# A change to a kernel

A Trainium2 kernel in Tile for eight cores. Each change is traced through the code before it is run; then its result is given, and at the end why.

## The inputs

From the reference program:

~~~python
D_MODEL = 1024
BATCH = 1
SEQ = 2048
DEPTH = 1
GRID_W = 64
CTX_LEN = 256
D_MIX = D_MODEL
D_ATTN = D_MIX // 2
D_POOL = D_MIX - D_ATTN
MLA_HEADS = 4
QK_NOPE_DIM = 128
QK_ROPE_DIM = 64
QK_HEAD_DIM = QK_NOPE_DIM + QK_ROPE_DIM
V_HEAD_DIM = D_ATTN // MLA_HEADS
Q_LORA_RANK = 256
KV_LORA_RANK = 128
ROPE_AXIS_DIM = QK_ROPE_DIM // 2
ROPE_BASE = 10000.0
POOL_WINDOWS = (2, 4, 8, 16)
POOL_GROUPS = len(POOL_WINDOWS)
POOL_GROUP_DIM = D_POOL // POOL_GROUPS
Q_BLOCK = 128
NORM_EPS = 1e-6
OFF_CQ = 0
OFF_CKV = OFF_CQ + Q_LORA_RANK
OFF_KR = OFF_CKV + KV_LORA_RANK
OFF_GA = OFF_KR + QK_ROPE_DIM
OFF_PIN = OFF_GA + D_ATTN
OFF_GP = OFF_PIN + D_POOL
D_IN_PROJ = OFF_GP + D_POOL
kernel_name = "hymba_mla_pool_adaln_prefix"
_drawn_inputs = setup_float32
def setup_float32(seed: int = 0) -> dict:
    key = jax.random.key(0)
    ks = jax.random.split(key, 20)
    f32 = jnp.float32
    nrm = lambda k, shape, s: jax.random.normal(k, shape, f32) * s
    return {
        "x": nrm(ks[0], (BATCH, SEQ, D_MODEL), 1.0),
        "c": nrm(ks[1], (BATCH, D_MODEL), 1.0),
        "ctx": nrm(ks[2], (BATCH, CTX_LEN, D_MODEL), 1.0),
        "c_ctx": nrm(ks[3], (D_MODEL,), 1.0),
        "w_mod": nrm(ks[4], (DEPTH, D_MODEL, 3 * D_MODEL), 0.5 * D_MODEL ** -0.5),
        "b_mod": nrm(ks[5], (DEPTH, 3 * D_MODEL), 0.02),
        "norm_g": 1.0 + nrm(ks[6], (DEPTH, D_MODEL), 0.1),
        "w_in": nrm(ks[7], (DEPTH, D_MODEL, D_IN_PROJ), D_MODEL ** -0.5),
        "q_lora_g": 1.0 + nrm(ks[8], (DEPTH, Q_LORA_RANK), 0.1),
        "w_uq": nrm(ks[9], (DEPTH, Q_LORA_RANK, MLA_HEADS * QK_HEAD_DIM), Q_LORA_RANK ** -0.5),
        "kv_lora_g": 1.0 + nrm(ks[10], (DEPTH, KV_LORA_RANK), 0.1),
        "w_ukv": nrm(ks[11], (DEPTH, KV_LORA_RANK, MLA_HEADS * (QK_NOPE_DIM + V_HEAD_DIM)), KV_LORA_RANK ** -0.5),
        "q_norm_g": 1.0 + nrm(ks[12], (DEPTH, QK_HEAD_DIM), 0.1),
        "k_norm_g": 1.0 + nrm(ks[13], (DEPTH, QK_HEAD_DIM), 0.1),
        "w_pool": nrm(ks[14], (DEPTH, POOL_GROUPS, POOL_GROUP_DIM, POOL_GROUP_DIM), POOL_GROUP_DIM ** -0.5),
        "pool_scale": 1.0 + nrm(ks[15], (DEPTH, D_POOL), 0.1),
        "w_out": nrm(ks[16], (DEPTH, D_MIX, D_MODEL), D_MIX ** -0.5),
    }
def setup_float32(seed=0):
    import zlib
    import numpy as np
    out = dict(_drawn_inputs(seed))
    spreads = {}
    factors = {'ctx': 8.0,
     'c_ctx': 8.0,
     'b_mod': 5.518,
     'norm_g': 2.944,
     'q_lora_g': 8.0,
     'w_uq': 4.885,
     'kv_lora_g': 8.0,
     'q_norm_g': 8.0,
     'k_norm_g': 8.0,
     'pool_scale': 4.402}
    for name, (base, spread) in spreads.items():
        noise = np.random.default_rng([zlib.crc32(name.encode()), seed]).standard_normal(out[name].shape)
        drawn = base * np.exp(spread * noise) if base else spread * noise
        out[name] = __import__('jax').numpy.asarray(drawn.astype(out[name].dtype))
    for name, factor in factors.items():
        out[name] = (out[name] * factor).astype(out[name].dtype)
    return out
def setup_inputs():
    return {k: jnp.asarray(v).astype(jnp.bfloat16) for k, v in setup_float32(0).items()}
~~~

## The kernel

This version passes the check below. Parts that the changes do not touch are left out, as marked.

~~~python
import contextlib
import numpy as np
import concourse.bass as bass
from concourse import mybir
from concourse.libnrt import (
    PhysicalAddress,
    get_dma_mask_from_physical,
    logical_to_physical_core_id,
)
AF = mybir.ActivationFunctionType
ALU = mybir.AluOpType
F32 = mybir.dt.float32
F16 = mybir.dt.float16
BF16 = mybir.dt.bfloat16
AX = mybir.AxisListType
PE, ACT, DVE, POOL, SP = (
    mybir.EngineType.PE,
    mybir.EngineType.Activation,
    mybir.EngineType.DVE,
    mybir.EngineType.Pool,
    mybir.EngineType.SP,
)
EPS = 1e-6
SCALE = 192.0 ** -0.5
GROUPS = [list(range(8))]
O_GA = 448
def input_shard_spec():
    every = ("core_a", "core_b", "hbm")
    return {
        "x": (None, every, None),
        "ctx": (None, every, None),
        "w_mod": (None, None, every),
        "b_mod": (None, every),
    }
def _swap(d):
    return d ^ 16
def _rope_table():
    t = np.arange(2048)
    row, col = (t // 64).astype(np.float32), (t % 64).astype(np.float32)
    inv = (10000.0 ** (-np.arange(16, dtype=np.float32) / 16)).astype(np.float32)
    ar, ac = row[:, None] * inv, col[:, None] * inv
    ang = np.concatenate([ar, ar, ac, ac], axis=-1)
    sign = np.concatenate([-np.ones(16), np.ones(16)] * 2).astype(np.float32)
    cs = np.concatenate([np.cos(ang), np.sin(ang) * sign], axis=-1).astype(np.float32)
    tab = np.zeros((8, 128, 288), np.float32)
    tab[:, :, :256] = cs.reshape(8, 256, 128).transpose(0, 2, 1)
    tab[:, :64, 256:] = 1.0
    return tab
def _const_table():
    t = np.zeros((3, 128, 128), np.float16)
    t[0] = np.eye(128)
    for p in range(128):
        for mm in range(128):
            if p % 64 == mm % 64:
                t[1, p, mm] = 1.0
    for mm in range(64):
        t[2, mm, mm] = 1.0
        t[2, 64 + _swap(mm), 64 + mm] = 1.0
    return np.ascontiguousarray(t.transpose(1, 0, 2))
def _band_tables():
# ... lines 61 to 72 left out
    return np.ascontiguousarray(own.reshape(8, 128, 2048)), np.ascontiguousarray(main[:, 256:])
def _route(arm, rank):
    phys = logical_to_physical_core_id(arm.logical - arm.logical % 8 + rank, arm.node_id_4)
    pa = PhysicalAddress.from_phys(phys, node_id=arm.node_id_4)
    return pa.pnc, pa.rid, get_dma_mask_from_physical(arm.pa.phys, phys)
def _bcast(ap, axis, n):
    a = ap.unsqueeze(axis)
    shape = list(a.shape)
    shape[axis] = n
    return a.broadcast_to(shape)
def kernel(tc, ins, outs):
    nc = tc.nc
    out = outs[0][0]
    x_d, ctx_d = ins["x"][0], ins["ctx"][0]
    w_in_d = ins["w_in"][0].rearrange("(k p) n -> p k n", p=128)
    w_out_d = ins["w_out"][0].rearrange("(k p) n -> p k n", p=128)
# ... lines 89 to 94 left out
    hal_d = nc.dram_tensor("halo_land", [2, 8, 8, 512], F16)
    vctx_d = nc.dram_tensor("vctx_land", [8, 32, 129], F16)
    yg_d = nc.dram_tensor("rows_land", [2, 8, 128, 1024], BF16)
    nc.scalar.preload_act_table_set("natural_log_exp_and_others")
    with contextlib.ExitStack() as top:
        cst = top.enter_context(tc.sbuf_pool(name="const", bufs=1))
        sm = top.enter_context(tc.sbuf_pool(name="small", bufs=4))
        mg = cst.tile([128, 8, 6], F32, name="mg")
        kn_g = cst.tile([128, 8, 256], F16, name="kn_g")
        kr_g = cst.tile([128, 8, 256], F16, name="kr_g")
        kx_g = cst.tile([128, 8, 2, 32], F16, name="kx_g")
        q_g = cst.tile([128, 8, 2, 128], F16, name="q_g")
        v_g = cst.tile([128, 16, 129], F16, name="v_g")
        vx_g = cst.tile([128, 2, 129], F16, name="vx_g")
        o_g = [cst.tile([128, 8, w], F16, name=f"o_g{i}") for i, w in enumerate((64, 32, 32))]
        ygp = [yg_d[0], yg_d[1, :, 0:64], yg_d[1, :, 64:128]]
        land = [mg[:], kn_g[:], kr_g[:], kx_g[:], q_g[:], v_g[:], vctx_d[:, :, :], hal_d[:, :, :, :]]
        land += [o[:] for o in o_g] + [yg_d[:, :, :, :]]
        cc = top.enter_context(tc.collective(replica_groups=GROUPS, shared_outs=land, sems=12))
        s_mod, s_k, s_q, s_v, s_pe = cc.sems[0:5]
        s_o, s_y = cc.sems[5:8], cc.sems[8:12]
        top.enter_context(tc.manual_schedule(engines={PE, ACT, DVE, POOL, SP}))
        q_u = [cst.tile([128, 2, 8, 64], F16, name="q_u0"), cst.tile([128, 2, 2, 8, 32], F16, name="q_u1")]
        o_s = [cst.tile([128, 8, w], F16, name=f"o_s{i}") for i, w in enumerate((64, 32, 32))]
        wk = top.enter_context(tc.sbuf_pool(name="work", bufs=3))
        pro_st = contextlib.ExitStack()
        pro = pro_st.enter_context(tc.sbuf_pool(name="pro", bufs=1))
        pp = pro_st.enter_context(tc.psum_pool(name="psum0", bufs=1))
        def PB(bank, name, dt=F32):
            return pp.tile([128, 512 if dt == F32 else 1024], dt, tag=f"b{bank}", bufs=1, name=name)
        ccv = pro.tile([128, 2, 8], BF16, name="ccv")
        wmod = pro.tile([128, 8, 384], BF16, name="wmod")
        xt = cst.tile([128, 2, 1024], BF16, name="xt")
        con = cst.tile([128, 3, 128], F16, name="con")
        xe = pro.tile([32, 1024], BF16, name="xe")
        bm = pro.tile([1, 384], BF16, name="bm")
        NV = 19
        vec = pro.tile([NV, 128], BF16, name="vec")
        V_NG, V_QL, V_KL, V_PS, V_QN, V_KN, V_QR, V_KR = 0, 8, 10, 11, 15, 16, 17, 18
        wlat = pro.tile([128, 8, 448], BF16, name="wlat")
        wukv = pro.tile([128, 1024], BF16, name="wukv")
        wuq = pro.tile([128, 2, 768], BF16, name="wuq")
        rope = pro.tile([128, 288], F32, name="rope")
        band = cst.tile([128, 2, 4, 256], F16, name="band")
        bandh = cst.tile([16, 4, 256], F16, name="bandh")
        wgate = cst.tile([128, 3, 8, 512], BF16, name="wgate")
        wpool = cst.tile([128, 4, 128], BF16, name="wpool")
        wout = cst.tile([128, 8, 1024], BF16, name="wout")
        def vrow(eng, at, n, src):
            eng.dma_start(out=vec[at : at + n, :], in_=src.rearrange("o (n f) -> (o n) f", f=128))
        nc.scalar.dma_start(out=wmod[:, 0:4, :], in_=w_mod_d[:, 0:4, :])
        nc.scalar.dma_start(out=wmod[:, 4:8, :], in_=w_mod_d[:, 4:8, :])
        nc.sync.dma_start(out=ccv[:, 0, :], in_=ins["c"][0, :].rearrange("(p k) -> p k", p=128))
        nc.sync.dma_start(out=ccv[:, 1, :], in_=ins["c_ctx"][:].rearrange("(p k) -> p k", p=128))
        nc.sync.dma_start(out=bm[:], in_=ins["b_mod"][0:1, :])
        nc.sync.dma_start(out=xt[:, 0, :], in_=x_d[0:128, :])
        nc.sync.dma_start(out=xt[:, 1, :], in_=x_d[128:256, :])
        nc.sync.dma_start(out=xe[:], in_=ctx_d[:, :])
        nc.sync.dma_start(out=con[:], in_=const_d[:, :, :])
        nc.sync.dma_start(out=wlat[:, 0:4, :], in_=w_in_d[:, 0:4, 0:448])
        vrow(nc.gpsimd, V_NG, 8, ins["norm_g"][0:1, :])
        vrow(nc.gpsimd, V_QL, 2, ins["q_lora_g"][0:1, :])
        vrow(nc.gpsimd, V_KL, 1, ins["kv_lora_g"][0:1, :])
        for n_at, r_at, nm_ in ((V_QN, V_QR, "q_norm_g"), (V_KN, V_KR, "k_norm_g")):
            vrow(nc.gpsimd, n_at, 1, ins[nm_][0:1, 0:128])
# ... lines 160 to 165 left out
        ones = cst.tile([128, 512], BF16, name="ones")
        nc.vector.memset(ones[:], 1.0)
        one = ones[:, 0:128]
        half = pro.tile([128, 1], BF16, name="half")
        nc.vector.memset(half[:], 0.5)
        epsc = cst.tile([128, 2], F32, name="epsc")
        nc.vector.memset(epsc[:, 0:1], EPS)
        nc.vector.memset(epsc[:, 1:2], EPS * EPS)
        sqkv = pro.tile([128, 384], BF16, name="sqkv")
        sqkr = pro.tile([128, 384], BF16, name="sqkr")
        sqkc = pro.tile([128, 4, 128], BF16, name="sqkc")
# ... lines 177 to 179 left out
        v_s = pro.tile([128, 4, 2, 2, 129], F16, name="v_s")
        vc_s = pro.tile([32, 4, 2, 129], F16, name="vc_s")
        nc.vector.memset(v_s[:, :, :, :, 128:129], 1.0)
        nc.vector.memset(vc_s[:, :, :, 128:129], 1.0)
        def warm(n):
            pw = PB(7, "pw")
            for _ in range(n):
                nc.tensor.matmul(pw[:], lhsT=one, rhs=ones[:], start=True, stop=True)
        def bulk_gate(j):
            nc.sync.dma_start(out=wgate[:, j], in_=w_in_d[:, :, O_GA + 512 * j : O_GA + 512 * j + 512])
        warm(11)
        ec = pro.tile([128, 16], F32, name="ec")
# ... lines 192 to 194 left out
        sc = pro.tile([128, 8, 2], F16, name="sc")
# ... lines 196 to 207 left out
        m = pro.tile([128, 6], F32, name="m")
        nc.vector.tensor_copy(m[:], pm[:, 0:6])
        n = cc.remote_dma_broadcast_einops(mg[:], m[:], remote_sem=s_mod, repeat="R p f -> S p R f")
        cc.wait_inc(s_mod, n, acquire=[mg[:]])
        nc.gpsimd.tensor_copy(wlat[0:1, 4, 0:1], m[0:1, 0:1])
        nc.sync.dma_start(out=wlat[:, 4:8, :], in_=w_in_d[:, 4:8, 0:448])
# ... lines 214 to 220 left out
        xn = pro.tile([128, 2, 1024], F16, name="xn")
        xen = pro.tile([32, 1024], F16, name="xen")
        ssx = pro.tile([128, 3], F32, name="ssx")
        rx = pro.tile([128, 3], F32, name="rx")
        def rstd(sl, n_):
            nc.scalar.activation(rx[:n_, sl], ssx[:n_, sl], AF.Ln, scale=1.0 / 1024, bias=epsc[:n_, 0:1])
            nc.scalar.activation(rx[:n_, sl], rx[:n_, sl], AF.Exp, scale=-0.5)
# ... lines 228 to 232 left out
        identb = pro.tile([NV, NV], BF16, name="identb")
        nc.vector.tensor_copy(identb[:], ident[0:NV, 0:NV])
        warm(6)
        pv = pp.tile([128, 1024], BF16, tag="b1", bufs=1, name="pv")
        nc.tensor.transpose(pv[:, 0:NV], vec[:], identb[:])
        cols = cst.tile([128, NV], F32, name="cols")
        grc = pro.tile([128, 2], BF16, name="grc")
        amul = pro.tile([128, 8, 2], F32, name="amul")
# ... lines 241 to 257 left out
        gcol = cst.tile([128, 8], F16, name="gcol")
        grow = cst.tile([128, 1024], F16, name="grow")
        nc.gpsimd.tensor_copy(gcol[:], mod[:, 16:24, 0])
        def gate_row(hf):
            pgr = PB((3, 5)[hf], f"pgr{hf}")
            for k in range(4):
                nc.tensor.matmul(
                    pgr[:, 128 * k : 128 * k + 128],
                    lhsT=gcol[:, 4 * hf + k : 4 * hf + k + 1].broadcast_to([128, 128]),
                    rhs=ident,
                    start=True,
                    stop=True,
                )
            return pgr
        wkr = pro.tile([128, 8, 128], BF16, name="wkr")
        wqr = pro.tile([128, 2, 4, 128], BF16, name="wqr")
# ... lines 274 to 290 left out
        gsw = pro.tile([128, 2], F32, name="gsw")
        csq = pro.tile([128, 256], F32, name="csq")
        csk = pro.tile([128, 288], F32, name="csk")
        hT = cst.tile([128, 8, 256], F16, name="hT")
        lkv, lkr, lq = PB(5, "lkv"), PB(6, "lkr"), PB(7, "lq")
        hx = pro.tile([128, 8, 32], F32, name="hx")
        order = (0, 4, 1, 5, 2, 6, 3, 7)
        hc = pro.tile([128, 8, 32], F16, name="hc")
# ... lines 299 to 322 left out
        def lq_mm(j, k0, k1):
            for k in range(k0, k1):
                nc.tensor.matmul(
                    lqs[j][:, 0:256],
                    lhsT=wlat[:, k, 128 * j : 128 * j + 128],
                    rhs=hT[:, k, :],
                    start=(k == 0),
                    stop=(k == 7),
                )
        latq = pro.tile([128, 2, 256], F16, name="latq")
        sqq = pro.tile([128, 2, 256], BF16, name="sqq")
        def lat_q(j):
            nc.vector.tensor_scalar(latq[:, j, :], lqs[j][:, 0:256], cols[:, V_QL + j : V_QL + j + 1], None, op0=ALU.mult)
        def sq_q(j):
            nc.scalar.activation(sqq[:, j, :], lqs[j][:, 0:256], AF.Square, scale=float((0.75 * EPS) ** 0.5))
        ckv_p, kr_p = lkv[:, 0:288], lkr[:, 0:288]
        nc.vector.tensor_scalar(csk[:], rope[:], gsw[:, 1:2], None, op0=ALU.mult)
        latkv = pro.tile([128, 288], F16, name="latkv")
# ... lines 341 to 343 left out
        tk = pro.tile([128, 288], F16, name="tk")
# ... lines 345 to 364 left out
        sqk = pro.tile([128, 4, 256], BF16, name="sqk")
# ... lines 366 to 368 left out
        arg = pro.tile([128, 15], F32, name="arg")
        zz = pro.tile([128, 3], F32, name="zz")
# ... lines 371 to 392 left out
        k4f = pro.tile([128, 4, 256], F32, name="k4f")
        kcs = pro.tile([128, 128], F32, name="kcs")
        krs = pro.tile([128, 288], F32, name="krs")
        r = pro.tile([128, 18], F32, name="r")
        rhi = pro.tile([128, 18], BF16, name="rhi")
        rlo = pro.tile([128, 18], BF16, name="rlo")
# ... lines 399 to 406 left out
        sq_q(1)
        def spread_col(dst, hi, lo, n_):
            for i, c in enumerate((hi, lo)):
                nc.tensor.matmul(dst, lhsT=c.broadcast_to([128, 128]), rhs=ident[:, 0:n_], start=(i == 0), stop=(i == 1))
        qr, qn = [PB(6, "qr0"), None], [None, None]
        sqn = pro.tile([128, 4, 256], BF16, name="sqn")
        sqr = pro.tile([128, 4, 256], BF16, name="sqr")
        def q_mm(dst, wsel, g):
            for h in (2 * g, 2 * g + 1):
                o = 256 * (h % 2)
                for j in range(2):
                    nc.tensor.matmul(dst[:, o : o + 256], lhsT=wsel(j, h), rhs=latq[:, j, :], start=(j == 0), stop=(j == 1))
        q_mm(qr[0], lambda j, h: wqr[:, j, h, :], 0)
        gqk = pro.tile([128, 1], F32, name="gqk")
        qrc = pro.tile([128, 4, 256], F32, name="qrc")
        def rope_q(g):
            hs = slice(2 * g, 2 * g + 2)
            nc.vector.tensor_tensor(
                qrc[:, hs, :], qr[g][:].rearrange("p (h c) -> p h c", h=2), _bcast(csq[:], 1, 2), op=ALU.mult
            )
        pin = cst.tile([128, 2, 512], F16, name="pin")
        halo = cst.tile([16, 512], F16, name="halo")
# ... lines 429 to 457 left out
        kn_s = pro.tile([128, 4, 2, 256], F16, name="kn_s")
        kr_s = pro.tile([128, 4, 2, 256], F16, name="kr_s")
        kx_s = pro.tile([128, 4, 2, 2, 32], F16, name="kx_s")
        krm = pro.tile([128, 288], F32, name="krm")
# ... lines 462 to 469 left out
        def keys_rope(g):
            hs = slice(2 * g, 2 * g + 2)
            bkv = bk[g][:].rearrange("p (h c) -> p h c", h=2)
            nc.vector.tensor_tensor(kr_s[:, hs, 0, :], _bcast(krm[:, 0:256], 1, 2), bkv, op=ALU.mult)
            nc.gpsimd.tensor_copy(kr_s[:, hs, 1, :], kr_s[:, hs, 0, :])
# ... lines 475 to 488 left out
        def pool_in(t, k0, k1):
            if k0 == 0:
                ph[t] = PB((6, 7)[t], f"ph{t}")
            for k in range(k0, k1):
                nc.tensor.matmul(
                    ph[t][:], lhsT=hT[:, k, 128 * t : 128 * t + 128], rhs=wgate[:, 1, k, :], start=(k == 0), stop=(k == 7)
                )
# ... lines 496 to 498 left out
        argq = pro.tile([128, 8], F32, name="argq")
        sql = pro.tile([128, 2], F32, name="sql")
# ... lines 501 to 510 left out
        for dst, src in (
            (kn_g[:], kn_s[:].rearrange("p h t c -> p (h t) c")),
            (kr_g[:], kr_s[:].rearrange("p h t c -> p (h t) c")),
            (kx_g[:].rearrange("p r z c -> p r (z c)"), kx_s[:].rearrange("p h t z c -> p (h t) (z c)")),
        ):
            n += cc.remote_dma_broadcast_einops(dst, src, remote_sem=s_k, rearrange="R p S c -> S p R c")
        cc.wait_inc(s_k, n, acquire=[kn_g[:], kr_g[:], kx_g[:]])
        qnf = pro.tile([128, 4, 256], F32, name="qnf")
        qhi = pro.tile([128, 8], BF16, name="qhi")
        qlo = pro.tile([128, 8], BF16, name="qlo")
# ... lines 521 to 534 left out
        q_s = pro.tile([128, 8, 2, 128], F16, name="q_s")
        qsv = q_s[:].rearrange("p (h t) z (m e) -> p h t z m e", t=2, e=2)
        def perm(ap, t):
            return ap.rearrange("p (h m t e) -> p h m t e", h=2, t=2, e=2)[:, :, :, t, :]
# ... lines 539 to 551 left out
        )
        cc.wait_inc(s_q, n, acquire=[q_g[:]])
        wv = wukv[:].rearrange("p (h s d) -> p h s d", h=4, s=2)[:, :, 1, :]
        for t in range(3):
            n_ = 128 if t < 2 else 32
            pvv = PB((5, 3, 0)[t], f"pvv{t}")
            nc.tensor.matmul(pvv[:n_, :], lhsT=latkv[:, 128 * t : 128 * t + n_], rhs=wv, start=True, stop=True)
            src = pvv[:n_, :].rearrange("p (h d) -> p h d", h=4)
            d0, d1 = (v_s[:, :, 0, t, 0:128], v_s[:, :, 1, t, 0:128]) if t < 2 else (vc_s[:, :, 0, 0:128], vc_s[:, :, 1, 0:128])
            nc.scalar.activation(d0, src, AF.Copy, scale=r[:n_, 12 + t : 13 + t])
            nc.gpsimd.tensor_copy(d1, d0)
        n = cc.remote_dma_broadcast_einops(
            v_g[:].rearrange("p (r a) d -> p r (a d)", r=8),
            v_s[:].rearrange("p h t a d -> p (h t) (a d)"),
            remote_sem=s_v,
            rearrange="R p S c -> S p R c",
        )
        n += cc.remote_dma_broadcast_einops(
            vctx_d[:, :, :], vc_s[:].rearrange("p h t d -> p (h t) d"), remote_sem=s_v, rearrange="R p S c -> S R p c"
        )
        cc.wait_inc(s_v, n, acquire=[v_g[:], vctx_d[:, :, :]])
        nc.sync.dma_start(out=vx_g[:], in_=vctx_d[:, :, :].rearrange("(z r) p d -> (r p) z d", z=2))
        pool_in(0, 6, 8)
        nc.scalar.copy(pin[:, 0, :], ph[0][:])
        pool_in(1, 0, 8)
        nc.scalar.copy(pin[:, 1, :], ph[1][:])
        n = cc.remote_dma_broadcast_einops(hal_d[0], pin[0:8, 0, :], remote_sem=s_pe, repeat="R p f -> S R p f")
        n += cc.remote_dma_broadcast_einops(hal_d[1], pin[120:128, 1, :], remote_sem=s_pe, repeat="R p f -> S R p f")
        cc.wait_inc(s_pe, n, acquire=[hal_d[:, :, :, :]])
        nc.sync.dma_start(out=halo[0:8, :], in_=hal_d[1, bass.ds((pid + 7) % 8, 1)].rearrange("o p f -> (o p) f"))
        nc.sync.dma_start(out=halo[8:16, :], in_=hal_d[0, bass.ds((pid + 1) % 8, 1)].rearrange("o p f -> (o p) f"))
        nc.sync.dma_start(out=wpool[:], in_=ins["w_pool"][0].rearrange("g c d -> c g d"))
        nc.sync.dma_start(out=bandh[:], in_=bandh_d[bass.ds(pid, 1)].rearrange("o p g c -> (o p) g c"))
        nc.sync.dma_start(
            out=band[:].rearrange("p k g c -> p (k g c)"), in_=band_d[bass.ds(pid, 1)].rearrange("o p c -> (o p) c")
        )
        bulk_gate(0)
        nc.sync.dma_start(out=wout[:, 0:4, :], in_=w_out_d[:, 0:4, :])
        nc.sync.dma_start(out=wout[:, 4:8, :], in_=w_out_d[:, 4:8, :])
        sg = cst.tile([128, 2, 4, 256], F16, name="sg")
        def gate_mm(pg, j, f2, f):
            for k in range(8):
                ff = 2 * f2 + f
                nc.tensor.matmul(
                    pg[:, 256 * f : 256 * f + 256],
                    lhsT=wgate[:, j, k, 128 * ff : 128 * ff + 128],
                    rhs=hT[:, k, :],
                    start=(k == 0),
                    stop=(k == 7),
                )
        pgr1 = gate_row(1)
        nc.scalar.copy(grow[:, 512:1024], pgr1[:])
        pro_st.close()
        at = top.enter_context(tc.sbuf_pool(name="att", bufs=1))
        pa_ = top.enter_context(tc.psum_pool(name="psum1", bufs=1))
        def FB(name):
            return pa_.tile([128, 512], F32, tag="f", bufs=1, name=name)
        qgv = q_g[:].rearrange("p r z (b m a w) -> p z b a r m w", b=2, a=2, w=4)
        q0v = q_u[0][:].rearrange("p z m (r b w) -> p z b r m w", r=8, b=2)
        q1v = q_u[1][:].rearrange("p z i m (r b e) -> p z i b r m e", r=8, b=2)
        def spread(a):
            for z in range(2):
                for b in range(2):
                    if a == 0:
                        nc.vector.tensor_copy(q0v[:, z, b], qgv[:, z, b, 0])
                    else:
                        for i in range(2):
                            nc.vector.tensor_copy(q1v[:, z, i, b], qgv[:, z, b, 1, :, :, 2 * i : 2 * i + 2])
        knf = kn_g[:].rearrange("p r c -> p (r c)")
        krf = kr_g[:].rearrange("p r c -> p (r c)")
        PIECES = ((0, 0), (1, 0), (1, 1))
        TILES = [(0, j) for j in range(4)] + [(1, 0), (1, 1), (2, 0), (2, 1)]
        NU = 24
        def qtile(pc, jj, z):
            if pc == 0:
                return q_u[0][:, z, 2 * jj : 2 * jj + 2, :].rearrange("p r c -> p (r c)")
            return q_u[1][:, z, pc - 1, 4 * jj : 4 * jj + 4, :].rearrange("p r c -> p (r c)")
        sS, nmt, pS, tS, pTS, poS = {}, {}, {}, {}, {}, {}
        def qk(g):
            ti, u = divmod(g, 3)
            pc, jj = TILES[ti]
            if u == 0:
                nmt[ti] = sm.tile([128, 3], F32, name="nmt")
            s = sS[g] = pa_.tile([128, 1024], F32, tag="s", bufs=2, name="s")
            for c0, cn in ((0, 512), (512, 256)):
                k0 = 768 * u + c0
                for z, kf in ((0, knf), (1, krf)):
                    rhs = kf[:, k0 : k0 + cn] if k0 < 2048 else kx_g[:, :, z, :]
                    nc.tensor.matmul(s[:, c0 : c0 + cn], lhsT=qtile(pc, jj, z), rhs=rhs, start=(z == 0), stop=(z == 1))
        def soft_max(g):
            ti, u = divmod(g, 3)
            s, nm = sS[g], nmt[ti][:, u : u + 1]
            nc.vector.tensor_reduce(nm, s[:, 0:768], axis=AX.X, op=ALU.min)
        def soft_exp(g):
            ti, u = divmod(g, 3)
            s, nm = sS.pop(g), nmt[ti][:, u : u + 1]
            p = pS[g] = wk.tile([128, 768], F16, name="p")
            nc.scalar.activation(p[:], s[:, 0:768], AF.Exp, scale=-1.0, bias=nm)
        def flip(g):
            p = pS.pop(g)
            tp = pa_.tile([128, 1024], F16, tag="t", bufs=1, name="tp")
            for j in range(6):
                nc.tensor.transpose(tp[:, 128 * j : 128 * j + 128], p[:, 128 * j : 128 * j + 128], ident)
            pT = pTS[g] = wk.tile([128, 768], F16, name="pT")
            if g % 3 == 2:
                nc.vector.tensor_copy(pT[:], tp[:, 0:768])
            else:
                nc.scalar.copy(pT[:], tp[:, 0:768])
        def pv_mm(g):
            ti, u = divmod(g, 3)
            if u == 0:
                poS[ti] = pa_.tile([128, 512], F32, tag="o", bufs=2, name="po")
            pT = pTS.pop(g)
            for j in range(6):
                kt = 6 * u + j
                rhs = v_g[:, kt, :] if kt < 16 else vx_g[:, kt - 16, :]
                nc.tensor.matmul(
                    poS[ti][:, 129 * u : 129 * u + 129], lhsT=pT[:, 128 * j : 128 * j + 128], rhs=rhs, start=(j == 0), stop=(j == 5)
                )
        onS = {}
        def combine(ti):
            po = poS[ti]
            pov = po[:, 0:387].rearrange("p (u d) -> p u d", u=3)
            nm = nmt.pop(ti)
            nmin = sm.tile([128, 1], F32, name="nmin")
            nc.vector.tensor_reduce(nmin[:], nm[:], axis=AX.X, op=ALU.min)
            w = sm.tile([128, 3], F32, name="w")
            nc.scalar.activation(w[:], nm[:], AF.Exp, scale=-1.0, bias=nmin[:])
            return po, pov, w
        def combine2(ti, po, pov, w):
            poS.pop(ti)
            acc = wk.tile([128, 128], F32, bufs=2, name="acc")
            nc.vector.tensor_scalar(acc[:], pov[:, 0, 0:128], w[:, 0:1], None, op0=ALU.mult)
            lw = sm.tile([128, 3], F32, name="lw")
            rt = sm.tile([128, 1], F32, name="rt")
            nc.vector.scalar_tensor_tensor(lw[:], pov[:, :, 128], 1.0, w[:], op0=ALU.mult, op1=ALU.mult, accum_out=rt[:])
            acc1 = wk.tile([128, 128], F32, bufs=2, name="acc1")
            nc.vector.scalar_tensor_tensor(acc1[:], pov[:, 1, 0:128], w[:, 1:2], acc[:], op0=ALU.mult, op1=ALU.add)
            nc.vector.reciprocal(rt[:], rt[:])
            acc2 = wk.tile([128, 128], F32, bufs=2, name="acc2")
            nc.vector.scalar_tensor_tensor(acc2[:], pov[:, 2, 0:128], w[:, 2:3], acc1[:], op0=ALU.mult, op1=ALU.add)
            on = wk.tile([128, 128], F16, name="on")
            onS[ti] = (on, po)
            nc.vector.tensor_scalar(on[:], acc2[:], rt[:], None, op0=ALU.mult)
        def o_out(ti):
            pc, jj = TILES[ti]
            on, po = onS.pop(ti)
            to = po[:, 448:512].bitcast(F16)
            nc.tensor.transpose(to, on[:], ident)
            if pc == 0:
                dst = o_s[0][:, 2 * jj : 2 * jj + 2, :].rearrange("p r (w b) -> p r b w", b=16)
                src = to.rearrange("p (r b w) -> p r b w", r=2, b=16)
            else:
                dst = o_s[pc][:, 4 * jj : 4 * jj + 4, :].rearrange("p r (e b) -> p r b e", b=16)
                src = to.rearrange("p (r b e) -> p r b e", r=4, b=16)
            nc.vector.tensor_copy(dst, src)
        pooled = at.tile([128, 4, 256], F16, name="pooled")
        brp = at.tile([128, 4, 256], F16, name="brp")
        wg = at.tile([128, 4, 1024], F16, name="wg")
        base = at.tile([128, 2, 1024], F32, name="base")
        pend = []
        evac = []
        def silu_of(gh, dst):
            e = wk.tile([128, 512], F32, bufs=2, name="e")
            def act0():
                nc.scalar.activation(e[:], gh, AF.Exp, scale=-1.0)
            def act1():
                nc.scalar.activation(e[:], e[:], AF.Ln, bias=1.0)
            def act2():
                nc.scalar.activation(e[:], e[:], AF.Exp, scale=-1.0)
                nc.gpsimd.tensor_tensor(dst, gh, e[:], op=ALU.mult)
            pend.extend([act0, act1, act2])
        def sg_of(j, f2):
            return sg[:, min(j, 1), 2 * f2 : 2 * f2 + 2, :].rearrange("p f c -> p (f c)")
        def gates(j, f2):
            pg = FB("pg")
            gate_mm(pg, j, f2, 0)
            yield
            gate_mm(pg, j, f2, 1)
            gh = wk.tile([128, 512], F16, bufs=2, name="gh")
            def ev():
                nc.vector.tensor_copy(gh[:], pg[:])
                silu_of(gh[:], sg_of(j, f2))
            evac.append(ev)
            yield
        def pool_mean(g2):
            pq = FB("pq")
            for g in range(2):
                gg = 2 * g2 + g
                d, fs = pq[:, 256 * g : 256 * g + 256], slice(128 * gg, 128 * gg + 128)
                for k in range(2):
                    nc.tensor.matmul(d, lhsT=pin[:, k, fs], rhs=band[:, k, gg, :], start=(k == 0), stop=False)
                nc.tensor.matmul(d, lhsT=halo[:, fs], rhs=bandh[:, gg, :], start=False, stop=True)
            dst = pooled[:, 2 * g2 : 2 * g2 + 2, :].rearrange("p g c -> p (g c)")
            evac.append(lambda: nc.vector.tensor_copy(dst, pq[:]))
            yield
        def pool_mix(g2):
            py = FB("py")
            for g in range(2):
                nc.tensor.matmul(
                    py[:, 256 * g : 256 * g + 256], lhsT=wpool[:, 2 * g2 + g, :], rhs=pooled[:, 2 * g2 + g, :], start=True, stop=True
                )
            def ev():
                for g in range(2):
                    gg = 2 * g2 + g
                    nc.vector.scalar_tensor_tensor(
                        brp[:, gg, :],
                        py[:, 256 * g : 256 * g + 256],
                        cols[:, V_PS + gg : V_PS + gg + 1],
                        sg[:, 1, gg, :],
                        op0=ALU.mult,
                        op1=ALU.mult,
                    )
            evac.append(ev)
            yield
        def rows_base(a, hf):
            pb = FB("pb")
            sl = slice(512 * hf, 512 * hf + 512)
            for g in range(4):
                nc.tensor.matmul(
                    pb[:], lhsT=brp[:, g, 128 * a : 128 * a + 128], rhs=wout[:, 4 + g, sl], start=(g == 0), stop=(g == 3)
                )
            def ev():
                nc.vector.tensor_tensor(base[:, a, sl], pb[:], grow[:, sl], op=ALU.mult)
                nc.gpsimd.tensor_tensor(base[:, a, sl], base[:, a, sl], xt[:, a, sl], op=ALU.add)
            evac.append(ev)
            yield
        def fold(k):
            nc.gpsimd.tensor_tensor(wg[:, k, :], wout[:, k, :], grow[:], op=ALU.mult)
        n_in = sum(
            bin(get_dma_mask_from_physical(logical_to_physical_core_id(r, 0), logical_to_physical_core_id(0, 0))).count("1")
            for r in range(8)
        )
        yo = at.tile([128, 2, 1024], BF16, name="yo")
        bra = at.tile([128, 2, 4, 128], F16, name="bra")
        def send_o(pc):
            n = cc.remote_dma_broadcast_einops(o_g[pc][:], o_s[pc][:], remote_sem=s_o[pc], rearrange="R p S c -> S p R c")
            cc.wait_inc(s_o[pc], n, acquire=[o_g[pc][:]])
        def mult_o(pc):
            a, ih = PIECES[pc]
            p0, p1 = (0, 128) if pc == 0 else (64 * ih, 64 * ih + 64)
            if pc == 0:
                bv = bra[:, 0].rearrange("p h (i t c) -> p t h i c", i=2, t=2)
                ov = o_g[0][:].rearrange("p (h t) (i c) -> p t h i c", t=2, i=2)
                sv = sg[:, 0, :, 0:128].rearrange("p h (i t c) -> p t h i c", i=2, t=2)
                for t in range(2):
                    nc.vector.tensor_tensor(bv[:, t], ov[:, t], sv[:, t], op=ALU.mult)
            else:
                nc.vector.tensor_tensor(
                    bra[:, 1, :, p0:p1],
                    o_g[pc][:].rearrange("p (h t) c -> p h (t c)", t=2),
                    sg[:, 0, :, 128 + p0 : 128 + p1],
                    op=ALU.mult,
                )
        def send_y(a, p0, p1, sl, sem):
            for arm in tc.SwitchCoreId([POOL], n=128):
                pnc, rid, mask = _route(arm, 0)
                cc.remote_dma(
                    yg_d[a, arm.logical % 8, p0:p1, sl],
                    yo[p0:p1, a, sl],
                    remote_sem=sem,
                    pid=pnc,
                    routing_id=rid,
                    dma_engine_mask=mask,
                )
        def store_y(pc, sl, sem):
            a, ih = PIECES[pc]
            p0, p1 = (0, 128) if pc == 0 else (64 * ih, 64 * ih + 64)
            cc.wait_inc(sem, n_in, acquire=[ygp[pc][:, :, sl]])
            nc.sync.dma_start(
                out=out.rearrange("(r a p) f -> a r p f", r=8, a=2)[a, :, p0:p1, sl], in_=ygp[pc][:, :, sl]
            )
        def project(pc):
            a, ih = PIECES[pc]
            p0, p1 = (0, 128) if pc == 0 else (64 * ih, 64 * ih + 64)
            for hf in range(2):
                py_ = FB("py_") if pc < 2 or hf else pa_.tile([128, 512], F32, tag="o", bufs=2, name="py_")
                sl = slice(512 * hf, 512 * hf + 512)
                for h in range(4):
                    nc.tensor.matmul(py_[0:p1, :], lhsT=bra[:, a, h, 0:p1], rhs=wg[:, h, sl], start=(h == 0), stop=(h == 3))
                def ev(py_=py_, sl=sl):
                    nc.vector.tensor_tensor(yo[p0:p1, a, sl], py_[p0:p1, :], base[p0:p1, a, sl], op=ALU.add)
                evac.append(ev)
                yield
                if pc == 2:
                    send_y(a, p0, p1, sl, s_y[2 + hf])
            if pc < 2:
                send_y(a, p0, p1, slice(0, 1024), s_y[pc])
            for arm in tc.SwitchCoreId([POOL, SP], n=128):
                if arm.logical % 8 == 0:
                    if pc < 2:
                        store_y(pc, slice(0, 1024), s_y[pc])
                    else:
                        store_y(2, slice(0, 512), s_y[2])
                        store_y(2, slice(512, 1024), s_y[3])
            yield
        gp0, gp1, g0, g1 = gates(2, 0), gates(2, 1), gates(0, 0), gates(0, 1)
        plan = {
            0: (gp1,),
            1: (gp1,),
# ... lines 852 to 861 left out
            12: (rows_base(1, 0),),
            13: (rows_base(1, 1),),
        }
        pj = [project(i) for i in range(3)]
        plan.update({16: (pj[0],), 17: (pj[0],), 18: (pj[0],), 21: (pj[1],), 22: (pj[1],)})
        spread(0)
        for g in range(2):
            qk(g)
            soft_max(g)
            soft_exp(g)
            next(gp0)
        flip(0)
        held = {}
        for g in range(NU):
            ti = g // 3 - 1
            if g + 2 < NU:
                qk(g + 2)
            if g % 3 == 1 and ti >= 0:
                o_out(ti)
                if ti == 3:
                    send_o(0)
                if ti == 5:
                    send_o(1)
            while evac:
                evac.pop(0)()
            if g + 2 < NU:
                soft_max(g + 2)
            if g == 21:
                mult_o(1)
            if g == 23:
                next(pj[1], 0)
            pv_mm(g)
            if g + 1 < NU:
                flip(g + 1)
            if g + 2 < NU:
                soft_exp(g + 2)
            if g % 3 == 0 and ti >= 0:
                combine2(ti, *held.pop(ti))
            if g % 3 == 1:
                held[ti + 1] = combine(ti + 1)
            for _ in range(2 if g % 3 == 1 else 1):
                if pend:
                    pend.pop(0)()
            if g == 5:
                spread(1)
            if g in (10, 11, 12, 13):
                fold(g - 10)
            if g == 16:
                mult_o(0)
            for it in plan.get(g, ()):
                next(it, 0)
        combine2(7, *held.pop(7))
        while evac:
            evac.pop(0)()
        def warm2(n):
            pw = pa_.tile([128, 1024], F32, tag="s", bufs=2, name="pw")
            for _ in range(n):
                nc.tensor.matmul(pw[:, 0:512], lhsT=one, rhs=ones[:], start=True, stop=True)
        warm2(6)
        o_out(7)
        send_o(2)
        warm2(6)
        mult_o(2)
        for _ in pj[2]:
            while evac:
                evac.pop(0)()
~~~

## The check

Each version is built for the chip and then run in the instruction-level simulator with its race detector on. The run must end, and the outputs must be finite and agree with the reference within bounds. A version can fail by a data race, a semaphore race, a deadlock, NaN or inf, wrong values, a read of memory that it has not written, or a refusal by the build. The simulator fills memory that was never written with NaN and refuses most reads of bytes that still belong to an earlier tile. Tile gives a tile its slot at its first write; tiles of one tag take their slots in the order in which the code first writes them, while other ready work may be reordered; a deadlock over slots is found when the kernel is built.

## Change 1, to the kernel above

~~~diff
--- before.py
+++ after.py
@@ -106,16 +106,16 @@
         q_g = cst.tile([128, 8, 2, 128], F16, name="q_g")
         v_g = cst.tile([128, 16, 129], F16, name="v_g")
         vx_g = cst.tile([128, 2, 129], F16, name="vx_g")
-        o_g = [cst.tile([128, 8, w], F16, name=f"o_g{i}") for i, w in enumerate((64, 32, 32))]
-        ygp = [yg_d[0], yg_d[1, :, 0:64], yg_d[1, :, 64:128]]
+        o_g = [cst.tile([128, 8, w], F16, name=f"o_g{i}") for i, w in enumerate((64, 32, 16, 16))]
+        ygp = [yg_d[0], yg_d[1, :, 0:64], yg_d[1, :, 64:96], yg_d[1, :, 96:128]]
         land = [mg[:], kn_g[:], kr_g[:], kx_g[:], q_g[:], v_g[:], vctx_d[:, :, :], hal_d[:, :, :, :]]
         land += [o[:] for o in o_g] + [yg_d[:, :, :, :]]
-        cc = top.enter_context(tc.collective(replica_groups=GROUPS, shared_outs=land, sems=12))
+        cc = top.enter_context(tc.collective(replica_groups=GROUPS, shared_outs=land, sems=15))
         s_mod, s_k, s_q, s_v, s_pe = cc.sems[0:5]
-        s_o, s_y = cc.sems[5:8], cc.sems[8:12]
+        s_o, s_y = cc.sems[5:9], cc.sems[9:15]
         top.enter_context(tc.manual_schedule(engines={PE, ACT, DVE, POOL, SP}))
         q_u = [cst.tile([128, 2, 8, 64], F16, name="q_u0"), cst.tile([128, 2, 2, 8, 32], F16, name="q_u1")]
-        o_s = [cst.tile([128, 8, w], F16, name=f"o_s{i}") for i, w in enumerate((64, 32, 32))]
+        o_s = [cst.tile([128, 8, w], F16, name=f"o_s{i}") for i, w in enumerate((64, 32, 16, 16))]
         wk = top.enter_context(tc.sbuf_pool(name="work", bufs=3))
         pro_st = contextlib.ExitStack()
         pro = pro_st.enter_context(tc.sbuf_pool(name="pro", bufs=1))
@@ -125,6 +125,7 @@
         ccv = pro.tile([128, 2, 8], BF16, name="ccv")
         wmod = pro.tile([128, 8, 384], BF16, name="wmod")
         xt = cst.tile([128, 2, 1024], BF16, name="xt")
+        xb = cst.tile([128, 1024], BF16, name="xb")
         con = cst.tile([128, 3, 128], F16, name="con")
         xe = pro.tile([32, 1024], BF16, name="xe")
         bm = pro.tile([1, 384], BF16, name="bm")
@@ -580,6 +581,12 @@
         cc.wait_inc(s_pe, n, acquire=[hal_d[:, :, :, :]])
         nc.sync.dma_start(out=halo[0:8, :], in_=hal_d[1, bass.ds((pid + 7) % 8, 1)].rearrange("o p f -> (o p) f"))
         nc.sync.dma_start(out=halo[8:16, :], in_=hal_d[0, bass.ds((pid + 1) % 8, 1)].rearrange("o p f -> (o p) f"))
+        nc.sync.dma_start(out=xb[0:64, :], in_=x_d[128:192, :])
+        for t in range(2):
+            for e in range(2):
+                nc.sync.dma_start(
+                    out=xb[64 + 32 * e + 16 * t : 80 + 32 * e + 16 * t, :], in_=x_d[192 + 32 * t + 16 * e : 208 + 32 * t + 16 * e, :]
+                )
         nc.sync.dma_start(out=wpool[:], in_=ins["w_pool"][0].rearrange("g c d -> c g d"))
         nc.sync.dma_start(out=bandh[:], in_=bandh_d[bass.ds(pid, 1)].rearrange("o p g c -> (o p) g c"))
         nc.sync.dma_start(
@@ -608,6 +615,7 @@
             return pa_.tile([128, 512], F32, tag="f", bufs=1, name=name)
         qgv = q_g[:].rearrange("p r z (b m a w) -> p z b a r m w", b=2, a=2, w=4)
         q0v = q_u[0][:].rearrange("p z m (r b w) -> p z b r m w", r=8, b=2)
+        q2v = q_u[1][:].rearrange("p z i m c -> p z i (m c)")[:, :, 1].rearrange("p z (e m r b) -> p z e b r m", e=2, m=8, r=8)
         q1v = q_u[1][:].rearrange("p z i m (r b e) -> p z i b r m e", r=8, b=2)
         def spread(a):
             for z in range(2):
@@ -615,16 +623,19 @@
                     if a == 0:
                         nc.vector.tensor_copy(q0v[:, z, b], qgv[:, z, b, 0])
                     else:
-                        for i in range(2):
-                            nc.vector.tensor_copy(q1v[:, z, i, b], qgv[:, z, b, 1, :, :, 2 * i : 2 * i + 2])
+                        nc.vector.tensor_copy(q1v[:, z, 0, b], qgv[:, z, b, 1, :, :, 0:2])
+                        for e in range(2):
+                            nc.vector.tensor_copy(q2v[:, z, e, b], qgv[:, z, b, 1, :, :, 2 + e])
         knf = kn_g[:].rearrange("p r c -> p (r c)")
         krf = kr_g[:].rearrange("p r c -> p (r c)")
-        PIECES = ((0, 0), (1, 0), (1, 1))
-        TILES = [(0, j) for j in range(4)] + [(1, 0), (1, 1), (2, 0), (2, 1)]
+        PIECES = ((0, 0, 128), (1, 0, 64), (1, 64, 96), (1, 96, 128))
+        TILES = [(0, j) for j in range(4)] + [(1, 0), (1, 1), (2, 0), (3, 0)]
         NU = 24
         def qtile(pc, jj, z):
             if pc == 0:
                 return q_u[0][:, z, 2 * jj : 2 * jj + 2, :].rearrange("p r c -> p (r c)")
+            if pc > 1:
+                return q_u[1][:, z, 1].rearrange("p m c -> p (m c)")[:, 128 * (pc - 2) : 128 * (pc - 2) + 128]
             return q_u[1][:, z, pc - 1, 4 * jj : 4 * jj + 4, :].rearrange("p r c -> p (r c)")
         sS, nmt, pS, tS, pTS, poS = {}, {}, {}, {}, {}, {}
         def qk(g):
@@ -701,6 +712,8 @@
             if pc == 0:
                 dst = o_s[0][:, 2 * jj : 2 * jj + 2, :].rearrange("p r (w b) -> p r b w", b=16)
                 src = to.rearrange("p (r b w) -> p r b w", r=2, b=16)
+            elif pc > 1:
+                dst, src = o_s[pc][:].rearrange("p r c -> p (r c)"), to
             else:
                 dst = o_s[pc][:, 4 * jj : 4 * jj + 4, :].rearrange("p r (e b) -> p r b e", b=16)
                 src = to.rearrange("p (r b e) -> p r b e", r=4, b=16)
@@ -754,11 +767,16 @@
             def ev():
                 for g in range(2):
                     gg = 2 * g2 + g
+                    ps = cols[:, V_PS + gg : V_PS + gg + 1]
+                    pyg, sgg = py[:, 256 * g : 256 * g + 256], sg[:, 1, gg, :]
                     nc.vector.scalar_tensor_tensor(
-                        brp[:, gg, :],
-                        py[:, 256 * g : 256 * g + 256],
-                        cols[:, V_PS + gg : V_PS + gg + 1],
-                        sg[:, 1, gg, :],
+                        brp[:, gg, 0:192], pyg[:, 0:192], ps, sgg[:, 0:192], op0=ALU.mult, op1=ALU.mult
+                    )
+                    nc.vector.scalar_tensor_tensor(
+                        brp[:, gg, 192:256].rearrange("p (e t b) -> p t e b", e=2, t=2),
+                        pyg[:, 192:256].rearrange("p (t e b) -> p t e b", e=2, t=2),
+                        ps,
+                        sgg[:, 192:256].rearrange("p (t e b) -> p t e b", e=2, t=2),
                         op0=ALU.mult,
                         op1=ALU.mult,
                     )
@@ -773,7 +791,7 @@
                 )
             def ev():
                 nc.vector.tensor_tensor(base[:, a, sl], pb[:], grow[:, sl], op=ALU.mult)
-                nc.gpsimd.tensor_tensor(base[:, a, sl], base[:, a, sl], xt[:, a, sl], op=ALU.add)
+                nc.gpsimd.tensor_tensor(base[:, a, sl], base[:, a, sl], (xt[:, 0, sl], xb[:, sl])[a], op=ALU.add)
             evac.append(ev)
             yield
         def fold(k):
@@ -788,22 +806,29 @@
             n = cc.remote_dma_broadcast_einops(o_g[pc][:], o_s[pc][:], remote_sem=s_o[pc], rearrange="R p S c -> S p R c")
             cc.wait_inc(s_o[pc], n, acquire=[o_g[pc][:]])
         def mult_o(pc):
-            a, ih = PIECES[pc]
-            p0, p1 = (0, 128) if pc == 0 else (64 * ih, 64 * ih + 64)
+            a, p0, p1 = PIECES[pc]
             if pc == 0:
                 bv = bra[:, 0].rearrange("p h (i t c) -> p t h i c", i=2, t=2)
                 ov = o_g[0][:].rearrange("p (h t) (i c) -> p t h i c", t=2, i=2)
                 sv = sg[:, 0, :, 0:128].rearrange("p h (i t c) -> p t h i c", i=2, t=2)
                 for t in range(2):
                     nc.vector.tensor_tensor(bv[:, t], ov[:, t], sv[:, t], op=ALU.mult)
+            elif pc == 1:
+                nc.vector.tensor_tensor(
+                    bra[:, 1, :, p0:p1],
+                    o_g[1][:].rearrange("p (h t) c -> p h (t c)", t=2),
+                    sg[:, 0, :, 128 + p0 : 128 + p1],
+                    op=ALU.mult,
+                )
             else:
                 nc.vector.tensor_tensor(
-                    bra[:, 1, :, p0:p1],
-                    o_g[pc][:].rearrange("p (h t) c -> p h (t c)", t=2),
-                    sg[:, 0, :, 128 + p0 : 128 + p1],
+                    bra[:, 1, :, p0:p1].rearrange("p h (t c) -> p h t c", t=2),
+                    o_g[pc][:].rearrange("p (h t) c -> p h t c", t=2),
+                    sg[:, 0, :, 192:256].rearrange("p h (t e b) -> p e h t b", t=2, e=2)[:, pc - 2],
                     op=ALU.mult,
                 )
-        def send_y(a, p0, p1, sl, sem):
+        def send_y(pc, sl, sem):
+            a, p0, p1 = PIECES[pc]
             for arm in tc.SwitchCoreId([POOL], n=128):
                 pnc, rid, mask = _route(arm, 0)
                 cc.remote_dma(
@@ -815,36 +840,45 @@
                     dma_engine_mask=mask,
                 )
         def store_y(pc, sl, sem):
-            a, ih = PIECES[pc]
-            p0, p1 = (0, 128) if pc == 0 else (64 * ih, 64 * ih + 64)
+            a, p0, p1 = PIECES[pc]
+            src = ygp[pc][:, :, sl]
+            if pc < 2:
+                dst = out.rearrange("(r a p) f -> a r p f", r=8, a=2)[a, :, p0:p1, sl]
+            else:
+                dst = out.rearrange("(r a i t e b) f -> a i e r t b f", r=8, a=2, i=2, t=2, e=2)[1, 1, pc - 2][:, :, :, sl]
+                src = src.rearrange("r (t b) f -> r t b f", t=2)
             cc.wait_inc(sem, n_in, acquire=[ygp[pc][:, :, sl]])
-            nc.sync.dma_start(
-                out=out.rearrange("(r a p) f -> a r p f", r=8, a=2)[a, :, p0:p1, sl], in_=ygp[pc][:, :, sl]
-            )
+            if pc < 2:
+                nc.sync.dma_start(out=dst, in_=src)
+            else:
+                for t in range(2):
+                    nc.sync.dma_start(out=dst[:, t], in_=src[:, t])
+        HALVES = (slice(0, 512), slice(512, 1024))
+        WHOLE = (slice(0, 1024),)
+        PARTS = (HALVES, WHOLE, WHOLE, HALVES)
+        SEMS = ((0, 1), (2,), (3,), (4, 5))
+        def store(pc):
+            for arm in tc.SwitchCoreId([POOL, SP], n=128):
+                if arm.logical % 8 == 0:
+                    for sl, sem in zip(PARTS[pc], SEMS[pc]):
+                        store_y(pc, sl, s_y[sem])
         def project(pc):
-            a, ih = PIECES[pc]
-            p0, p1 = (0, 128) if pc == 0 else (64 * ih, 64 * ih + 64)
+            a, p0, p1 = PIECES[pc]
             for hf in range(2):
                 py_ = FB("py_") if pc < 2 or hf else pa_.tile([128, 512], F32, tag="o", bufs=2, name="py_")
-                sl = slice(512 * hf, 512 * hf + 512)
+                sl = HALVES[hf]
                 for h in range(4):
                     nc.tensor.matmul(py_[0:p1, :], lhsT=bra[:, a, h, 0:p1], rhs=wg[:, h, sl], start=(h == 0), stop=(h == 3))
-                def ev(py_=py_, sl=sl):
+                def ev(py_=py_, sl=sl, hf=hf):
                     nc.vector.tensor_tensor(yo[p0:p1, a, sl], py_[p0:p1, :], base[p0:p1, a, sl], op=ALU.add)
+                    if len(PARTS[pc]) == 2:
+                        send_y(pc, sl, s_y[SEMS[pc][hf]])
+                    elif hf == 1:
+                        send_y(pc, WHOLE[0], s_y[SEMS[pc][0]])
+                    if hf == 1:
+                        store(pc)
                 evac.append(ev)
                 yield
-                if pc == 2:
-                    send_y(a, p0, p1, sl, s_y[2 + hf])
-            if pc < 2:
-                send_y(a, p0, p1, slice(0, 1024), s_y[pc])
-            for arm in tc.SwitchCoreId([POOL, SP], n=128):
-                if arm.logical % 8 == 0:
-                    if pc < 2:
-                        store_y(pc, slice(0, 1024), s_y[pc])
-                    else:
-                        store_y(2, slice(0, 512), s_y[2])
-                        store_y(2, slice(512, 1024), s_y[3])
-            yield
         gp0, gp1, g0, g1 = gates(2, 0), gates(2, 1), gates(0, 0), gates(0, 1)
         plan = {
             0: (gp1,),
@@ -862,8 +896,8 @@
             12: (rows_base(1, 0),),
             13: (rows_base(1, 1),),
         }
-        pj = [project(i) for i in range(3)]
-        plan.update({16: (pj[0],), 17: (pj[0],), 18: (pj[0],), 21: (pj[1],), 22: (pj[1],)})
+        pj = [project(i) for i in range(4)]
+        plan.update({16: (pj[0],), 17: (pj[0],), 20: (pj[1],), 21: (pj[1],)})
         spread(0)
         for g in range(2):
             qk(g)
@@ -882,14 +916,14 @@
                     send_o(0)
                 if ti == 5:
                     send_o(1)
+                if ti == 6:
+                    send_o(2)
             while evac:
                 evac.pop(0)()
             if g + 2 < NU:
                 soft_max(g + 2)
-            if g == 21:
+            if g == 20:
                 mult_o(1)
-            if g == 23:
-                next(pj[1], 0)
             pv_mm(g)
             if g + 1 < NU:
                 flip(g + 1)
@@ -911,17 +945,19 @@
             for it in plan.get(g, ()):
                 next(it, 0)
         combine2(7, *held.pop(7))
-        while evac:
-            evac.pop(0)()
         def warm2(n):
             pw = pa_.tile([128, 1024], F32, tag="s", bufs=2, name="pw")
             for _ in range(n):
                 nc.tensor.matmul(pw[:, 0:512], lhsT=one, rhs=ones[:], start=True, stop=True)
-        warm2(6)
+        warm2(5)
         o_out(7)
-        send_o(2)
-        warm2(6)
+        send_o(3)
         mult_o(2)
         for _ in pj[2]:
             while evac:
                 evac.pop(0)()
+        warm2(3)
+        mult_o(3)
+        for _ in pj[3]:
+            while evac:
+                evac.pop(0)()
~~~

### Trace

1. Hunks in diff order.
 - `o_g`, `o_s`: widths (64, 32, 32) become (64, 32, 16, 16). `ygp` gets four pieces. `sems` goes 12 to 15, with `s_o` = 5:9 and `s_y` = 9:15.
 - `xb`: new BF16 [128, 1024] in `cst`, filled by five SP DMAs from `x_d`.
 - `spread(1)`, `qtile`, `o_out`: second half of `q_u[1]` goes through new view `q2v`, in the order (e m r b).
 - `PIECES`, `TILES`: four pieces; the last two tiles are (2,0) and (3,0).
 - `pool_mix`, `rows_base`: columns 192:256 of `brp` permuted; `xb` replaces `xt[:, 1]`.
 - `mult_o`, `send_y`, `store_y`, `store`, `project`: four pieces; sends and stores move into `ev`.
 - Schedule: `pj[0]` at 16, 17; `pj[1]` at 20, 21; `send_o(2)` at ti 6; new tail.

2. Semaphores. `cc.sems[5:9]` gives four for `s_o` and `cc.sems[9:15]` six for `s_y`. `SEMS = ((0, 1), (2,), (3,), (4, 5))` uses indices 0 to 5 once each. `zip(PARTS[pc], SEMS[pc])` pairs two halves for pieces 0 and 3, one whole for 1 and 2. Each core sends once per semaphore, and `store_y` waits `n_in` once per semaphore. No semaphore serves two transfers, so no other increment can meet a wait.

3. Query order. `q2v[:, z, e, b]` is [p, r 8, m 8] at column 128e + 16m + 2r + b of the 256 columns of `q_u[1][:, z, 1]`. The source `qgv[:, z, b, 1, :, :, 2 + e]` is also [p, r, m]. With e, b in {0,1}, columns 0 to 255 are each written once: e=0, m=0, r=0, b=0 gives 0; e=1, m=3, r=4, b=1 gives 185; the last gives 255. `q1v[:, z, 0, b]` covers i=0 as before. All is written at g=5; the first piece-1 `qk` is `qk(12)`, issued at g=10. `qtile(3, 0, z)` takes columns 128:256, a legal 128-wide stationary operand.

4. Does the output land at the right destination? Formerly piece 2 put dest m, column 16e + (2r+b) in `o_s[2]`. Now tile columns for fixed e are 16m + (2r+b), and `o_s[pc][:].rearrange("p r c -> p (r c)")` is 16r + c with r the destination. `to` is 64 fp32 words seen as 128 fp16, so both are [128, 128]. They agree.

5. `mult_o(2)` and `(3)`. The old token for source half t was 128 + 64 + 32t + 16e + b. The new gate view `"p h (t e b) -> p e h t b"` at `[:, pc - 2]` reads 192 + 32t + 16e + b. The `bra` column is p0 + 16t + b, with p0 = 64 + 32e. So row 64 + 32e + 16t + b of the new order stands for token 192 + 32t + 16e + b. Shapes are [128, 4, 2, 16] on all three operands, three free dimensions, as many as the piece-0 multiply has.

6. Do residual and pool rows follow the same permutation? `xb[64 + 32 * e + 16 * t ...]` takes `x_d[192 + 32 * t + 16 * e ...]`: e=0,t=1 gives row 80 from 224; e=1,t=0 gives row 96 from 208; the last ends at 128 from 256. Rows 0:64 come from 128:192. All 128 rows are written. `brp` column 192 + 32e + 16t + b takes input 192 + 32t + 16e + b. Columns 0:192 go straight. `rows_base(1, hf)` then forms `base[:, 1]` in the permuted order with `xb`. The PSUM input remains the only PSUM tensor of that VectorE instruction, with `sgg` in SBUF and `ps` a pointer scalar; the Trainium skill allows one PSUM tensor input per VectorE instruction.

7. `store_y`. `out` as (r a i t e b) at [1, 1, pc-2] is [r, t, b, f], row 256r + 192 + 32t + 16e + b. The source is `ygp[pc]` rows 64 + 32e + (16t + b) of the landing. Both halves t are stored, each [8, 16, f]. Order undone exactly.

8. Partition starts. `yo[p0:p1, 1]`, `py_[p0:p1]` and `base[p0:p1]` start at 64 (32 rows) or 96 (32 rows); all three start in one quadrant. The matmul for piece 2 reads `bra[:, 1, h, 0:96]`: columns 0:64 from `mult_o(1)`, 64:96 from `mult_o(2)`. Piece 3 reads 0:128, with 96:128 from `mult_o(3)`. No unwritten column is read.

9. Evacuation timing. `pj[0]`: hf 0 matmuls at g=16, `ev` at g=17 sends half 0; hf 1 at g=17 after that drain, `ev` at g=18 sends half 1 and calls `store(0)`. Tag "f" has one slot and each earlier tile's reader is emitted before the next writer. `pj[1]`: hf 0 at 20, `ev` 21; hf 1 at 21, `ev` 22 sends the whole and stores. The generators end at the second yield, but nothing follows the loop any more, since the store lives in `ev`. The late-bound `hf` is fixed by `hf=hf`; `pc`, `a`, `p0`, `p1` belong to each generator.

10. Tail. Is anything lost with the removed `while evac` after `combine2(7, ...)`? The printed plan ends at 21 and g=22 and 23 drain, while the left-out plan entries sit between keys 1 and 12, so the list is empty. For "o" with two slots: `po` of ti 6 is last read by `o_out(6)` at g=22; `po` of ti 7 by `o_out(7)`, ahead of `pj[2]`. `py_` of piece 2 hf 0 takes the first, `py_` of piece 3 hf 0 the second. "f" is drained between `pj[2]` and `pj[3]`. No slot cycle.

11. Cross-core waiting. On core 0 `store(0)` at g=18 may hold POOL before `send_o(1)` at g=19. Can another core's piece-0 send depend on core 0's `send_o(1)`? It needs `o_g[0]` (sent g=13) only, so no. `send_o(2)` at g=22 comes ahead of that trip's evacuation, so ahead of `store(1)`. `store(1)` precedes `send_o(3)`; it needs others' piece 1, which needs `o_g[1]`, sent at 19. `store(2)` waits for piece 2 from all, needing `o_g[2]`, sent by core 0 at 22. `store(3)` needs `o_g[3]`, sent before `store(2)`. PE and DVE stalls at `mult_o(1)`, g=20, wait for sends issued at 19 on every core. The order has no cycle.

12. Sends against writes. The whole-row send of piece 1 or 2 is traced after both `yo` writes; halves send only their own slice; `yo`, `o_s`, `o_g` and the landing slices are each written once. Nothing overwrites a buffer in flight. `xb` is read by GpSimd from g=13 on, and the loads precede it in the trace, so a tracked dependency covers them.

13. Space. `xb` adds 2048 bytes; the `o` widths still total 128. Printed `cst` tiles come to about 96 KB with `xb`, `work` to about 19 KB, `pro` to about 84 KB: about 199 KB against about 213 KB (208 KiB). These leave about 14 KB.

14. Weighing. The riskiest new access is the piece-2/3 token permutation, where `bra`, `brp`, `xb` and the final `out` view must agree; `[1, 1, pc - 2]` in `store_y` matched with `xb[64 + 32 * e + 16 * t ...]` closes it. Remaining doubt lies in space and builder limits on semaphores or 32-byte remote rows, about which nothing printed decides. The forecast is a pass.

Verdict before the run: it passes the check (chance of passing: 86 in 100).

### Result

The version was refused by the build.

~~~text
AssertionError: scalar_tensor_tensor: out lowers to [[1024, 128], [16, 2], [32, 2], [1, 16]], which has 3 free dimensions of more than one element; the compiler back end takes at most two besides the partition dimension (contiguous dimensions merge: slice or rearrange the operand so that they do, or issue one scalar_tensor_tensor per outer index) (the compiler back end: "ScalarTensorTensor instruction requires 2D or 3D inputs")
~~~

## Trying a fix

The build refuses the output of a `scalar_tensor_tensor`: `[[1024, 128], [16, 2], [32, 2], [1, 16]]`. That is the new second call in `pool_mix`. In `brp`, a partition row is 4 x 256 = 1024 elements, and the view `"p (e t b) -> p t e b"` walks t by 16, e by 32 and b by 1. Neither t and e nor e and b join into one run in that order, so three free dimensions remain where two are allowed. The views of `pyg` and `sgg` are contiguous and merge; only the output exceeds the limit. A repair has to keep the permuted columns that `xb`, `bra` and `store_y` expect, so it splits the call, here by e: the output is 32 consecutive columns, and each input steps 32 and 1. The three-dimensional operands in `mult_o` belong to `tensor_tensor`, whose old piece-0 call passes with a like `sg` view. The `scalar_tensor_tensor` calls in `combine2` have at most one free dimension.

~~~diff
--- before.py
+++ after.py
@@ -773,12 +773,13 @@
                         brp[:, gg, 0:192], pyg[:, 0:192], ps, sgg[:, 0:192], op0=ALU.mult, op1=ALU.mult
                     )
-                    nc.vector.scalar_tensor_tensor(
-                        brp[:, gg, 192:256].rearrange("p (e t b) -> p t e b", e=2, t=2),
-                        pyg[:, 192:256].rearrange("p (t e b) -> p t e b", e=2, t=2),
-                        ps,
-                        sgg[:, 192:256].rearrange("p (t e b) -> p t e b", e=2, t=2),
-                        op0=ALU.mult,
-                        op1=ALU.mult,
-                    )
+                    for e in range(2):
+                        nc.vector.scalar_tensor_tensor(
+                            brp[:, gg, 192 + 32 * e : 224 + 32 * e].rearrange("p (t b) -> p t b", t=2),
+                            pyg[:, 192:256].rearrange("p (t e b) -> p e t b", e=2, t=2)[:, e],
+                            ps,
+                            sgg[:, 192:256].rearrange("p (t e b) -> p e t b", e=2, t=2)[:, e],
+                            op0=ALU.mult,
+                            op1=ALU.mult,
+                        )
             evac.append(ev)
             yield
~~~

Each call now has an output of one merged run of 32 and inputs of [2, 16], at most two free dimensions. For e=0 and e=1 the outputs cover columns 192:224 and 224:256 once, with the same permutation as before, and PSUM stays the only PSUM input. No tile or semaphore is added. A later refusal that this one hid, such as space taken by `xb` or the new tail and store views, remains possible, but the printed code gives none. Chance of passing: 85 in 100.

The patched version passed the check.

The run confirms that splitting the call by e cures the refusal and that nothing behind it fails the check; it says nothing of a chip, where the patched version was not run. The patch writes the same elements to the same columns, adds no ordering and keeps the whole change. It replaces the one instruction for columns 192:256 by two, so each `gg` now issues three instead of two. No other printed `scalar_tensor_tensor` needs mending.

## Why change 1 failed

The deciding rule is the build's own and comes from its message: a `scalar_tensor_tensor` operand may keep at most two dimensions of more than one element besides the partition dimension, counted after contiguous dimensions merge. Before the change, the `pool_mix` call used plain slices such as `brp[:, gg, :]` and `sg[:, 1, gg, :]`, one free dimension each, which is within the limit.

On a chip. The build refuses this version, so no program exists and nothing reaches a chip.

The trace in hindsight. Step 6 went wrong. It checked the column arithmetic and "The PSUM input remains the only PSUM tensor of that VectorE instruction", but never lowered the output to steps and counts, so the legality of its shape was assumed. The printed `"p (e t b) -> p t e b"` gives the three steps before any run; the limit of two had to be known, since no printed line of the kernel states it.

Step 5 counted three free dimensions for `mult_o` and accepted them because the piece-0 multiply has as many. Once contiguous dimensions merge, the `sg` view still has three in both multiplies. That is evidence for `tensor_tensor` alone; no count was made for the other opcode.

Step 11's premise that `store(0)` "may hold POOL" is false: by default `cc.wait_inc` only declares a coming count and holds no engine, inside an arm too, so on core 0 the SP copies that read the landing rows are what waits. Step 2's "No semaphore serves two transfers" is too wide as well: on core 0 each `s_y` semaphore counts the sends of all eight cores, which `n_in` sums. The refusal turns on neither. Step 14 left its doubt on space, semaphores and remote rows, not on this operand; none of these stopped the patched version.

To carry over. When a change gives a `scalar_tensor_tensor` operand a new view, write each operand as [step, count], merge what is contiguous, and check that at most two free dimensions remain; a `tensor_tensor` with three is no evidence for it.
